# A change to a kernel

A Trainium2 kernel in Tile. Each change is traced through the code before it is run; then its result is given, and at the end why.

## The inputs

From the reference program:

~~~python
D_MODEL = 1024
BATCH = 1
SEQ = 256
DEPTH = 1
PLE_DIM = 256
HEAD_DIM = 64
D_MIX = D_MODEL
SB_HEADS = D_MIX // 2 // HEAD_DIM
RET_HEADS = D_MIX // 2 // HEAD_DIM
SB_WIDTH = SB_HEADS * HEAD_DIM
RET_WIDTH = RET_HEADS * HEAD_DIM
D_IN = 3 * SB_WIDTH + 4 * RET_WIDTH
Q_BLOCK = 128
RET_CHUNK = 128
ROPE_BASE = 10000.0
N_EXPERTS = 32
TOP_K = 4
D_EXPERT = D_MODEL
SWIGLU_LIMIT = 7.0
SWIGLU_ALPHA = 1.702
MOE_BLOCK = 128
EPS = 1e-6
GRID_W = 64
N_Q_HEADS = 8
N_KV_HEADS = 2
Q_PER_KV = N_Q_HEADS // N_KV_HEADS
ATTN_WIDTH = N_Q_HEADS * HEAD_DIM
KV_WIDTH = N_KV_HEADS * HEAD_DIM
ROPE_THETA = 10000.0
AXIAL_DIM = HEAD_DIM // 2
SSD_D_INNER = D_MODEL
SSD_HEADDIM = 64
SSD_HEADS = SSD_D_INNER // SSD_HEADDIM
SSD_GROUPS = 2
SSD_HEADS_PER_GROUP = SSD_HEADS // SSD_GROUPS
SSD_STATE = 128
CONV_K = 5
CHUNK = 128
CONV_CH = SSD_D_INNER + 2 * SSD_GROUPS * SSD_STATE
N_BRANCH = 2
D_FF = ((8 * D_MODEL // 3 + 255) // 256) * 256
D_IN_PROJ = sum(IN_SPLITS)
def setup_inputs(seed=0):
    out = dict(first_inputs(seed))
    for name, value in second_inputs(seed + 1).items():
        if name != "x":
            out[name + "_2"] = value
    return out
def setup_inputs(seed=0):
    import zlib
    import numpy as np
    out = dict(_drawn_inputs(seed))
    spreads = {}
    factors = {'sb_q_gain': 2.984,
     'b_up_gate': 4.549,
     'b_down': 5.169,
     'g_ple_norm': 8.0,
     'q_norm_2': 8.0,
     'k_norm_2': 8.0,
     'conv_b_2': 2.752}
    for name, (base, spread) in spreads.items():
        noise = np.random.default_rng([zlib.crc32(name.encode()), seed]).standard_normal(out[name].shape)
        drawn = base * np.exp(spread * noise) if base else spread * noise
        out[name] = __import__('jax').numpy.asarray(drawn.astype(out[name].dtype))
    for name, factor in factors.items():
        out[name] = (out[name] * factor).astype(out[name].dtype)
    return out
~~~

## The kernel

This version passes the check below. Parts that the changes do not touch are left out, as marked.

~~~python
import math
from contextlib import ExitStack
import numpy as np
import concourse.bass as bass
import concourse.tile as tile
from concourse import mybir
from concourse.masks import make_identity
F32 = mybir.dt.float32
F32R = mybir.dt.float32r
I32 = mybir.dt.int32
AF = mybir.ActivationFunctionType
ALU = mybir.AluOpType
AX = mybir.AxisListType
PSUM = bass.MemoryType.PSUM
P = 128
D = 1024
T = 256
EPS = 1e-6
NEG = -1e30
SLOTS = 64
CAP = 64
G = 4
STEPS1 = dict(qa=5.5, ka=11.36, decays=11, qb=17.5, columns=20, kb=20.15, stick=(12, 0.1), ret=(22.27, 1.1),
              gturn=(27, 0.95), gate=(27, 0.1))
STEPS2 = dict(rows=1.15, constants=1, rope=2, chain1=4.08, chain2=7.06, chain3=11.52, conv2=(6.1, 0.55), conv0=(10, 1.01), conv1=(14.0, 0.7),
              bt=12, cb=10.91, xs0=(15.01, 0), states0=17.5, xs1=(18.61, 0.57), k=(18, 0), kturn=21, q=(22.11, 0), qturn=(22.78, 0.65),
              decay=(16.69, 1.2), values=(20.5, 1), states1=29.3, attn=(23.87, 1.42), sigmoid0=(38, 0), gate=(35.49, 1.73),
# ... lines 28 to 31 left out
CW, CB, GMIX, GFFN, GPLE, G1PRE, G2PRE, GSSD, GNG, GNB = 0, 60, 72, 80, 88, 96, 104, 112, 120, 124
# ... lines 33 to 38 left out
def run(gen):
    for _ in gen:
        pass
def weave(steps, pieces, per=1):
    pieces = list(pieces)
    i = 0
    for gen in steps:
        for _ in gen:
            for _ in range(per):
                if pieces and pieces[0][0] <= i:
                    pieces.pop(0)[1]()
            i += 1
    for _, f in pieces:
# ... lines 52 to 62 left out
class Net:
    def __init__(self, tc, a, out, ctx):
        self.tc, self.nc, self.a, self.out, self.ctx = tc, tc.nc, a, out, ctx
        e = ctx.enter_context
        self.cp = e(tc.tile_pool(name="const", bufs=1))
# ... lines 68 to 75 left out
        self.sm = e(tc.tile_pool(name="small", bufs=2))
    def pool(self, es, name, bufs=1, **kw):
        return es.enter_context(self.tc.tile_pool(name=name, bufs=bufs, reuse_waits="tile", **kw))
# ... lines 79 to 90 left out
    def slot(self, w, n, pieces=1):
# ... lines 92 to 97 left out
        else:
            t = self.turn().rearrange("p i c f -> p (i c f)") if o[0] is self.ring else o[0].tile([P, 4096], F32, name="raw", tag=o[1])
            if pieces == 1:
# ... lines 101 to 105 left out
        for i, t in enumerate(ts):
# ... lines 107 to 118 left out
    def split(self, raw, c, n=512, kc=2):
        hi = self.wsp.tile([P, 2, 512], F32R, name="whi")
        lo = self.wsp.tile([P, 2, 512], F32R, name="wlo")
        self.hilo(hi[:, :kc, :n], lo[:, :kc, :n], raw[:, c:c + kc, :n])
        return hi, lo
# ... lines 124 to 127 left out
    def ahead_of(self, es, parts, feat, rms):
        raws = [self.chunk([w[half(i)] for w in parts]) for i in range(2)]
        units = [self.split(raws[0], 0)]
        def between(n):
            if n < 2:
                units.append(self.split(raws[n], 2 - 2 * n))
            else:
                self.r = rms()
        feat(between)
# ... lines 137 to 139 left out
    def lin(self, xh, xl, w, pool, ps, k0=0, nk=None, tag="lin", done=None, pre=(), last=None):
        nc = self.nc
        K, n = w.shape
        kn = K // P
        nk = nk or kn
        if not ps:
            ps.extend(pool.tile([P, 512], F32, name=f"ps_{tag}", tag=tag) for _ in range(2))
        units = []
        for c0 in range(0, kn, 4):
            kc = min(4, kn - c0)
            raw = pre[0][c0 // 4] if pre and c0 // 4 < len(pre[0]) else self.chunk([w[c0 * P:(c0 + kc) * P]])
            for c1 in range(0, kc, 2):
                units.append((k0 + c0 + c1, *(pre[1].pop(0) if pre and pre[1] else self.split(raw, c1, n))))
# ... lines 153 to 155 left out
                with ExitStack() as es:
                    for b in range(2):
                        xs = blk(b)
                        for k1, hi, lo in units:
                            for c in range(2):
                                k = k1 + c
                                nc.tensor.matmul(ps[b][:, :n], xh[:, k, xs], hi[:, c, :n], start=k == 0, stop=False)
                                nc.tensor.matmul(ps[b][:, :n], xh[:, k, xs], lo[:, c, :n], start=False, stop=False)
                                i = nc.tensor.matmul(ps[b][:, :n], xl[:, k, xs], hi[:, c, :n], start=False, stop=k == nk - 1)
# ... lines 165 to 172 left out
    def lin_t(self, xh, xl, parts, pool, tag="lin", done=None, pre=()):
        nc = self.nc
        nk = parts[0].shape[0] // P
        ps = [pool.tile([P, 2, T], F32, name=f"pt_{tag}", tag=tag) for _ in range(2)]
        for c0 in range(0, nk, 4):
            raw = pre[0][c0 // 4] if pre and c0 // 4 < len(pre[0]) else self.chunk([w[c0 * P:c0 * P + 512] for w in parts])
            for c1 in (0, 2):
                hi, lo = pre[1].pop(0) if pre and pre[1] else self.split(raw, c1)
                for c in range(2):
                    k = c0 + c1 + c
                    for j in range(4):
                        o = ps[j // 2][:, j % 2, :]
                        cs = blk(j)
                        nc.tensor.matmul(o, hi[:, c, cs], xh[:, k, :], start=k == 0 and j % 2 == 0, stop=False, skip_group_check=True)
                        nc.tensor.matmul(o, hi[:, c, cs], xl[:, k, :], start=False, stop=False, skip_group_check=True)
                        nc.tensor.matmul(o, lo[:, c, cs], xh[:, k, :], start=False, stop=k == nk - 1, skip_group_check=True)
# ... lines 189 to 191 left out
    def feat(self, x, gcol, hi, lo, pool, tag="m", between=None):
        for n in range(2):
            self.feat_half(x, gcol, hi, lo, pool, n, tag, between)
    def feat_half(self, x, gcol, hi, lo, pool, n, tag="m", between=None):
        nc = self.nc
        pools = pool if type(pool) is tuple else ((pool, tag),) * 2
        ps = [p.tile([P, 4, P], F32, name=f"tr_{t}", tag=t) for p, t in pools]
        for b in range(2):
            for c in range(4):
                nc.tensor.transpose(ps[b][:, c, :], x[:, b, blk(4 * n + c)], self.ident)
        with ExitStack() as es:
            if n == 1 and between:
                for ins in self.last:
                    es.enter_context(self.tc.issue_after(ins))
            for c in range(4):
                k = 4 * n + c
                g = self.gc[:, gcol + k:gcol + k + 1]
                for b in range(2):
                    i = nc.scalar.activation(hi[:, k, blk(b)], ps[b][:, c], AF.Copy, scale=g)
                    j = nc.vector.scalar_tensor_tensor(lo[:, k, blk(b)], ps[b][:, c], g, f32(hi[:, k, blk(b)]), ALU.mult, ALU.subtract)
                if c == PINC:
                    pin = i.ins, j.ins
                if between and (n, c) in BT:
                    with self.tc.issue_after(j.ins):
                        between(BT.index((n, c)))
        self.last, self.pin = (i.ins, j.ins), pin
# ... lines 218 to 237 left out
    def gain_row(self, ap, pool):
        nc = self.nc
        row = pool.tile([1, D], F32, name="growrow")
        nc.scalar.dma_start(row, ap)
        g = pool.tile([P, D], F32, name="growall")
        nc.gpsimd.partition_broadcast(g, row, channels=P)
# ... lines 244 to 255 left out
    def start(self):
        nc, cp, a = self.nc, self.cp, self.a
        nc.scalar.preload_act_table_set("natural_log_exp_and_others")
        self.xt = cp.tile([P, 2, D], F32, name="xt")
# ... lines 260 to 262 left out
        for n in range(2):
            for b in range(2):
                nc.sync.dma_start(self.xt[:, b, half(n)], a["x"][0][blk(b), half(n)])
# ... lines 266 to 269 left out
        self.raw1 = self.chunk([w[512:1024, 0:512]])
# ... lines 271 to 282 left out
    def columns(self, g8, pool, tag):
        ps = pool.tile([P, 8], F32, name="pvec8", tag=tag)
        self.nc.tensor.transpose(ps, g8, self.ident[:8, :8])
        self.nc.vector.tensor_copy(self.gc[:, GMIX:GMIX + 8], ps)
    def small_loads(self, pool):
# ... lines 288 to 309 left out
        for t, n in ((self.dtb, "dt_bias"), (self.alog, "a_log")):
            for i, d in enumerate("fb"):
                ap = a[f"{n}_{d}_2"]
                q.dma_start(t[:, i * 16:i * 16 + 16], bass.AP(tensor=ap.tensor, offset=ap.offset, ap=[[0, P], [1, 16]]))
        self.dskip = self.rows("d_skip_2", 16)
    def dma_start(self, out, in_):
        self.later.append(lambda: self.nc.sync.dma_start(out, in_))
    def more_columns(self, pool, tag):
        ps = pool.tile([P, P], F32, name="pvec", tag=tag)
        self.nc.tensor.transpose(ps, self.vec, self.ident)
        self.nc.vector.tensor_copy(self.gc[:, 0:GMIX], ps[:, 0:GMIX])
        self.nc.vector.tensor_copy(self.gc[:, GMIX + 8:], ps[:, GMIX + 8:])
        g = self.gc[:, GFFN:GFFN + 8].unsqueeze(2).to_broadcast([P, 8, 32])
        self.nc.gpsimd.tensor_tensor(self.wr, self.wr, g, op=ALU.mult)
    def trig(self, pool):
# ... lines 325 to 328 left out
        nc.gpsimd.iota(pi, pattern=[[0, 1]], base=0, channel_multiplier=1)
# ... lines 330 to 335 left out
        row = pool.tile([P, 2], F32, name="row")
        for b in range(2):
            nc.vector.tensor_scalar(row[:, b:b + 1], ge, 2.0 * b, None, ALU.add)
# ... lines 339 to 341 left out
        for i, v in enumerate(list(f1) + list(f2)):
            nc.gpsimd.memset(inv[:, i:i + 1], float(v))
        ang = pool.tile([P, 2, 64], F32, name="ang")
        for b in range(2):
            nc.vector.tensor_scalar(ang[:, b, 0:32], inv[:, 0:32], pos[:, b:b + 1], None, ALU.mult)
            nc.vector.tensor_scalar(ang[:, b, 32:48], inv[:, 32:48], row[:, b:b + 1], None, ALU.mult)
# ... lines 348 to 361 left out
        self.cos = cp.tile([P, 2, 64], F32, name="cos")
        nc.scalar.activation(self.sin, ang, AF.Sin)
        ca = pool.tile([P, 2, 64], F32, name="ca")
        nc.vector.scalar_tensor_tensor(ca, ang, -1.0, ang, ALU.mult, ALU.min)
        nc.vector.tensor_scalar(ca, ca, math.pi / 2, None, ALU.add)
        nc.scalar.activation(self.cos, ca, AF.Sin)
    def mixer(self, g8):
        nc, a, tc, xt = self.nc, self.a, self.tc, self.xt
        with ExitStack() as es:
# ... lines 371 to 384 stand in the diff
            for f in self.later[:6]:
                f()
            self.later = self.later[6:]
            r1 = self.rms(xt, p1.tile([P, 2], F32, name="r1"))
            w = a["w_in"][0]
            mh = p1.tile([P, 8, T], F32R, name="mixh")
            ml = p1.tile([P, 8, T], F32R, name="mixl")
            rope, K = {}, {}
            dv = self.big.tile([P, 2, 8, T], F32, name="dv", tag="g4")
# ... lines 394 to 411 left out
            def masks():
# ... lines 413 to 415 left out
                ntri = p1.tile([P, P], F32, name="ntri")
                nc.gpsimd.memset(ntri, -1.0)
                nc.gpsimd.affine_select(ntri, ntri, pattern=[[-1, P]], compare_op=ALU.is_ge, fill=0.0, base=0, channel_multiplier=1)
                nones = p1.tile([P, P], F32, name="nones")
                nc.gpsimd.memset(nones, -1.0)
# ... lines 421 to 424 left out
                K.update(bones=bones, ntri=ntri, nones=nones)
            def decays():
                dif_i = p2.tile([P, T], I32, name="dif_i", tag="gy2")
                nc.gpsimd.iota(dif_i, pattern=[[1, T]], base=0, channel_multiplier=-1)
                dif = p2.tile([P, T], F32, name="dif", tag="gy", bufs=4)
                nc.gpsimd.tensor_copy(dif, dif_i)
                nc.gpsimd.affine_select(dif, dif, pattern=[[1, T]], compare_op=ALU.is_ge, fill=-NEG, base=0, channel_multiplier=-1)
                dec = dv[:, 0]
                lg = np.log(np.float32(1.0) - np.float32(2.0) ** (np.float32(-5.0) - np.arange(8, dtype=np.float32)))
                for h in range(8):
                    nc.scalar.activation(dec[:, h, :], dif, AF.Exp, scale=float(lg[h]))
                K["dec"] = dec
            def group(col, done, **kw):
                return self.lin(xh, xl, w[:, half(col)], pl, [], done=done, **kw)
            def heads(rope_n, name, gc=None):
                q_ = []
                o = "qk".index(name[0]) * 4
                qT = turned["ab".index(name[1])][:, o:o + 4]
                def done(ps):
                    for b in range(2):
                        q = p2.tile([P, 8, 64], F32, name="hq", bufs=4)
                        nc.scalar.activation(q.rearrange("p h d -> p (h d)"), ps[b], AF.Copy, scale=r1[:, b:b + 1])
                        sq = p2.tile([P, 8, 64], F32, name="hsq")
                        nc.scalar.activation(sq.rearrange("p h d -> p (h d)"), ps[b], AF.Square, scale=r1[:, b:b + 1])
# ... lines 449 to 452 left out
                        if rope_n:
                            rc, rs = rope[rope_n]
                            sw = p2.tile([P, 8, 64], F32, name="hsq")
                            for hf in range(2):
                                s = slice(hf * 32, hf * 32 + 32)
                                o = slice((1 - hf) * 32, (1 - hf) * 32 + 32)
                                nc.vector.tensor_tensor(sw[:, :, s], q[:, :, o], rs[:, b, s].unsqueeze(1).to_broadcast([P, 8, 32]), op=ALU.mult)
                            nc.vector.tensor_tensor(q, q, rc[:, b, :].unsqueeze(1).to_broadcast([P, 8, 64]), op=ALU.mult)
                            nc.vector.tensor_tensor(q, q, sw, op=ALU.add)
# ... lines 462 to 468 stand in the diff
                            nc.scalar.activation(qT[:, :, blk(b)], pt, AF.Copy, scale=gc())
                        else:
                            nc.scalar.copy(qT[:, :, blk(b)], pt)
                return qT, done, turn
            vs = dv[:, 1].rearrange("p c t -> p (c t)").rearrange("p (i b f) -> p i b f", i=2, b=2)
            def plain(i, centre=False):
                v = vs[:, i]
                def done(ps):
                    for b in range(2):
                        nc.scalar.activation(v[:, b, :], ps[b], AF.Copy, scale=r1[:, b:b + 1])
                        if centre:
                            h = v[:, b, :].rearrange("p (h d) -> p h d", d=64)
                            m = self.sm.tile([P, 8], F32, name="hss")
                            nc.vector.tensor_reduce(m, h, AX.X, ALU.add)
# ... lines 483 to 500 stand in the diff
            qb, qb_done, qb_turn = heads("ret_q", "qb")
            kb, kb_done, kb_turn = heads("ret_k", "kb")
            vb, vb_done = plain(1, True)
            rg = p1.tile([P, 2, 512], F32, name="rg")
            def rg_done(ps):
                for b in range(2):
                    g = p2.tile([P, 512], F32, name="hq", bufs=4)
                    nc.scalar.activation(g, ps[b], AF.Copy, scale=r1[:, b:b + 1])
                    e = p2.tile([P, 512], F32, name="hsq")
                    nc.scalar.activation(e, g, AF.Abs)
                    nc.scalar.activation(e, e, AF.Exp, scale=-1.0)
                    nc.scalar.activation(e, e, AF.Ln, bias=1.0)
                    nc.vector.scalar_tensor_tensor(e, g, 0.0, e, ALU.min, ALU.subtract)
                    nc.scalar.activation(e, e, AF.Exp)
# ... lines 515 to 544 stand in the diff
                self.hilo(mh[:, c, :], ml[:, c, :], py)
            def stick(i):
                for f, c in ((stick1, i), (stick2, i - 1), (stick3, i - 2)):
                    if 0 <= c < 4:
# ... lines 549 to 564 stand in the diff
                y2 = p2.tile([P, T], F32, name="gy2")
                nc.scalar.activation(y2, py, AF.Square)
                pv = py_.tile([P, T], F32, name="pv", tag="y")
                nc.tensor.matmul(pv, K["bones"], y2, start=True, stop=True)
                nc.scalar.activation(y2, pv, AF.Ln, bias=self.epsc)
                nc.scalar.activation(y2, y2, AF.Exp, scale=-0.5)
                R["y2", c] = y2
            def ret4(c):
                y = p2.tile([P, T], F32, name="gy", bufs=4)
                nc.vector.tensor_tensor(y, R["py", c], R["y2", c], op=ALU.mult)
                nc.vector.tensor_scalar(y, y, self.gc[:, GNG + c:GNG + c + 1], self.gc[:, GNB + c:GNB + c + 1], ALU.mult, ALU.add)
                R["y", c] = y
            def gate_turn(i):
                pg = pl.tile([P, 2, T], F32, name="pg", tag="lin")
                for c in range(2):
                    for b in range(2):
                        nc.tensor.transpose(pg[:, c, blk(b)], rg[:, b, blk(2 * i + c)], self.ident)
                g = p2.tile([P, 2, T], F32, name="hq", bufs=4)
                nc.scalar.copy(g, pg)
                R["g", i] = g
            def ret5(c):
                y = R["y", c]
# ... lines 587 to 593 stand in the diff
            def wout(hf, done=None):
                for n in range(2):
                    yield from self.lin(mh, ml, a["w_out"][0][half(hf), half(n)], pl, po[n], k0=4 * hf, nk=8,
                                        done=(lambda ps, n=n: done(n, ps)) if done else None)
            def add(n, ps):
# ... lines 599 to 613 stand in the diff
            with ExitStack() as e1:
                for i, _ in enumerate(wout(1, add)):
                    if i == 1:
                        e1.enter_context(tc.issue_after(self.mm))
    def moe(self, stop=None):
        nc, a, tc, xt = self.nc, self.a, self.tc, self.xt
        NG = 32 // G
        with ExitStack() as es:
            b1 = self.pool(es, "moe1")
            hn = b1.tile([P, 2, D], F32, name="hn")
# ... lines 624 to 629 left out
            p_up = self.pool(es, "psup", 2, space=PSUM)
            p_h = self.pool(es, "psh", 2, space=PSUM)
            p_y = self.pool(es, "psy", 2, space=PSUM)
            p_m = self.pool(es, "psm", 2, space=PSUM)
# ... lines 634 to 639 left out
            S, SG, XST, CG, Y, H, U = {}, {}, {}, {}, {}, {}, {}
            extra = []
            flat = lambda t: t.rearrange("p e s -> p (e s)")
            def select(g):
                es_ = slice(g * G, g * G + G)
                S[g] = [b1.tile([P, G, SLOTS], F32, name=f"S{b}") for b in range(2)]
                SG[g] = [b1.tile([P, G, SLOTS], F32, name=f"SG{b}") for b in range(2)]
                XST[g] = (self.big if g % 2 else b1).tile([P, 8, G, SLOTS], F32, name="xst", tag="g3" if g % 2 else "xst")
                for b in range(2):
                    nc.vector.tensor_tensor(S[g][b], iota.unsqueeze(1).to_broadcast([P, G, SLOTS]),
                                            posm[:, b, es_].unsqueeze(2).to_broadcast([P, G, SLOTS]), op=ALU.is_equal)
            def select_gates(g):
                es_ = slice(g * G, g * G + G)
                for b in range(2):
                    nc.gpsimd.tensor_tensor(SG[g][b], S[g][b],
                                            gates[:, b, es_].unsqueeze(2).to_broadcast([P, G, SLOTS]), op=ALU.mult)
            def gather(g, k2):
                ps = p_m.tile([P, 2, G, SLOTS], F32, name="pg", tag="m")
                for kk in range(2):
                    for b in range(2):
                        nc.tensor.matmul(flat(ps[:, kk]), hn[:, b, blk(2 * k2 + kk)], flat(S[g][b]), start=b == 0 and kk == 0, stop=b == 1, skip_group_check=True)
# ... lines 661 to 666 left out
            def gather1(k):
                o = p_m.tile([P, G, SLOTS], F32, name="pg1", tag="m")
                for b in range(2):
                    nc.tensor.matmul(flat(o), hn[:, b, blk(k)], flat(S[0][b]), start=b == 0, stop=b == 1)
                turn_out(0, k, o, k % 2)
            def turn_out(g, k, o, on):
# ... lines 673 to 675 left out
                else:
                    nc.scalar.activation(x, o, AF.Copy, scale=gain)
# ... lines 678 to 685 left out
            def normed(n):
                o = lambda b: hn[:, b, half(n)].rearrange("t (j c p) -> t j c p", j=2, c=2)
                i = lambda b: xt[:, b, half(n)].rearrange("t (j p c) -> t j c p", j=2, c=2)
                nc.scalar.activation(o(0), i(0), AF.Copy, scale=r[:, 0:1])
                nc.gpsimd.tensor_scalar(o(1), i(1), r[:, 1:2], 0.0, ALU.mult, ALU.add)
            def up(ex, ahead=None):
                xst, i = XST[ex // G], ex % G
                ps = [p_up.tile([P, 512], F32, name="pu") for _ in range(2)]
                for k in range(8):
# ... lines 695 to 699 left out
                    for j in range(2):
                        for q in range(2):
                            nc.tensor.matmul(ps[j][q * 64:q * 64 + 64], xst[:, k, i], raw[:, half(2 * q + j)], start=k == 0, stop=k == 7, skip_group_check=True)
# ... lines 703 to 708 left out
            def act(ex):
                u = U.pop(ex)
                hT = b1.tile([P, 8, SLOTS], F32, name="hT31", tag="xst") if ex == 31 else b2.tile([P, 8, SLOTS], F32, name="hT")
                for j in range(2):
# ... lines 713 to 721 left out
                    nc.scalar.activation(sg, gl, AF.Sigmoid, scale=1.702)
# ... lines 723 to 726 left out
            def down(ex):
                hT = H.pop(ex)
                py = p_y.tile([P, 512], F32, name="py", tag="y")
                for k in range(8):
                    if k % 4 == 0:
                        raw = self.slot(a["w_down"][0, ex][k * P:k * P + 512], 4, 2 if ex == 31 and k else 1)
                    for n in range(2):
                        i = nc.tensor.matmul(py[n * 64:n * 64 + 64], hT[:, k], raw[k % 4][:, half(n)], start=k == 0, stop=k == 7, skip_group_check=True)
# ... lines 735 to 739 left out
                nc.scalar.copy(y[:, 0], py[0:64])
                nc.vector.tensor_copy(y[:, 1], py[64:128])
            def combine(c, last=False):
                for n in range(2):
                    for b in range(2):
# ... lines 745 to 747 left out
                        s = xt[:, b, half(n)]
                        nc.vector.tensor_tensor(s, s, po, op=ALU.add)
            with tc.manual_schedule(engines={mybir.EngineType.PE, mybir.EngineType.SP}):
# ... lines 751 to 761 left out
                for ex in range(1, 32):
                    g, i = ex // G, ex % G
                    if ex == 20:
                        self.retire = lambda: extra.append(self.ple_proj(p_m, gates))
# ... lines 766 to 798 left out
    def ple_proj(self, p_m, gates):
        nc, a, xt = self.nc, self.a, self.xt
# ... lines 801 to 810 left out
        def steps():
# ... lines 812 to 830 left out
            for n in range(2):
                for b in range(2):
                    po = p_m.tile([P, 512], F32, name="pbd", tag="m")
                    nc.tensor.matmul(po, gT[:, blk(b)], bd[:, half(n)], start=True, stop=True)
                    s = xt[:, b, half(n)]
# ... lines 836 to 838 left out
    def more_tokens(self, flag, posm, gates, hn, b1, ring3, p_up, p_m):
        nc, a, tc, xt = self.nc, self.a, self.tc, self.xt
        more = nc.values_load(flag[0:1, 0:1], min_val=0, max_val=1)
        with tc.If(more > 0, label="more"):
# ... lines 843 to 855 left out
            with tc.For_i(0, 32, 1) as ev:
# ... lines 857 to 862 left out
                for f in range(8):
                    v = []
                    for i in range(2):
                        wt = ring3.tile([P, 8, P], F32, name="wtf", tag="r0")
                        for c in range(2):
                            nc.sync.dma_start(wt[:, c::2], wu[:, :, c, blk(8 * i + f)])
                        ps = p_up.tile([P, T], F32, name="pf", tag="pu")
                        for k in range(8):
                            nc.tensor.matmul(ps, wt[:, k], xT[:, k], start=k == 0, stop=k == 7)
                        t = b1.tile([P, T], F32, name="hf", tag=("S1", "SG1")[i])
                        nc.vector.tensor_scalar(t, ps, bc[:, 8 * i + f:8 * i + f + 1], 7.0, ALU.add, ALU.min)
                        v.append(t)
                    nc.scalar.activation(ha[:, f], v[0], AF.Sigmoid, scale=1.702)
# ... lines 876 to 878 left out
                for n in range(2):
                    pb = [p_m.tile([P, 512], F32, name="pfd", tag="m") for _ in range(2)]
                    for k in range(8):
                        if k % 2 == 0:
                            wt = ring3.tile([P, 2, 512], F32, name="wdf", tag="r0")
                            nc.sync.dma_start(wt, wd[:, k:k + 2, half(n)])
                        for b in range(2):
                            nc.tensor.matmul(pb[b], ha[:, k, blk(b)], wt[:, k % 2], start=k == 0, stop=k == 7)
                    for b in range(2):
                        nc.vector.scalar_tensor_tensor(xt[:, b, half(n)], pb[b], gc[:, b:b + 1], xt[:, b, half(n)], ALU.mult, ALU.add)
    def turn_half(self, n, pool, tag):
        if n == 0:
            self.rT = self.big.tile([P, 8, T], F32, name="rT", tag="g3")
            self.ss = self.sm.tile([P, 2, 2], F32, name="ss4")
        for b in range(2):
            self.turn_quarter(n, b, pool, tag)
    def turn_quarter(self, n, b, pool, tag, both=False):
        nc, xt = self.nc, self.xt
        nc.scalar.activation(self.junk, xt[:, b, half(n)], AF.Square, accum_out=self.ss[:, b, n:n + 1])
        ps = pool.tile([P, 4, P], F32, name="ptr", tag=tag)
        for c in range(4):
            nc.tensor.transpose(ps[:, c, :], xt[:, b, blk(4 * n + c)], self.ident)
# ... lines 901 to 904 left out
    def route(self, b1, b2, p_h, p_y, p_m, gates, posm, iota, bT, flag):
        nc, a, tc, xt = self.nc, self.a, self.tc, self.xt
        with ExitStack() as es:
            pl = self.pool(es, "route")
# ... lines 909 to 911 left out
            nc.gpsimd.iota(io_i, pattern=[[1, SLOTS]], base=1, channel_multiplier=0)
# ... lines 913 to 916 left out
            nc.gpsimd.affine_select(ustr, self.ones, pattern=[[1, P]], compare_op=ALU.is_gt, fill=0.0, base=0, channel_multiplier=-1)
# ... lines 918 to 923 left out
            if self.rT is None:
                self.turn_half(0, p_y, "y")
# ... lines 926 to 928 left out
            def logits(n, b):
                for j in range(4):
                    k = 4 * n + j
                    nc.tensor.matmul(p4[j * 32:j * 32 + 32, blk(b)], self.wr[:, k], rT[:, k, blk(b)], start=n == 0 and b == 0, stop=n == 1, skip_group_check=True)
# ... lines 933 to 944 left out
            for b in range(2):
                nc.tensor.matmul(pr[:, b], l4[:, blk(b)], id4, start=b == 0, stop=True, skip_group_check=True)
            ex = gt
            m8 = pl.tile([P, 2, 8], F32, name="m8")
            cg = pl.tile([P, 2], F32, name="cgt")
# ... lines 950 to 954 left out
            nc.vector.tensor_tensor(gt, lg, wide(m8[:, :, 3:4]), op=ALU.is_gt)
# ... lines 956 to 970 left out
            nc.tensor.matmul(pp[:, 1], self.ones, sel[:, 0], start=False, stop=True, skip_group_check=True)
            nc.vector.scalar_tensor_tensor(posm, pp, 1.0, sel, ALU.add, ALU.mult)
            yield r
            nm = pl.tile([P, 2], F32, name="nm")
            sm = pl.tile([P, 2], F32, name="smx")
            nc.vector.tensor_scalar(nm, m8[:, :, 0], -1.0, None, ALU.mult)
            for b in range(2):
                nc.scalar.activation(ex[:, b], lg[:, b], AF.Exp, bias=nm[:, b:b + 1])
# ... lines 979 to 982 left out
            m = pl.tile([P, 1], F32, name="om")
# ... lines 984 to 987 left out
            mr = pl.tile([1, 1], F32, name="omr")
# ... lines 989 to 991 left out
    def ple(self, pools):
        nc, a, xt = self.nc, self.a, self.xt
        p1, p2, pw, pm = pools
        skipped = [self.turn()[:, 0, 0, 0:1] for _ in range(2)]
# ... lines 996 to 998 left out
        xh, xl = xhl[:, 0], xhl[:, 1]
        w = a["w_ple_gate"][0]
        def done(n, ps):
            for b in range(2):
                gt = p2.tile([P, 512], F32, name="gt", tag="hT")
                s = xt[:, b, half(n)]
                nc.scalar.activation(gt, ps[b], AF.Sigmoid, scale=r[:, b:b + 1])
                nc.vector.tensor_tensor(gt, gt, self.pj[:, b, half(n)], op=ALU.mult)
                nc.vector.tensor_tensor(s, s, gt, op=ALU.add)
        with ExitStack() as es:
            r, pre = self.ahead_of(es, [w[:, half(0)]], lambda f: self.feat(xt, GPLE, xh, xl, pm, between=f),
                                   lambda: self.rms(xt, p1.tile([P, 2], F32, name="rple", tag="rple")))
            for t in skipped:
                nc.gpsimd.tensor_copy(t, r[:, 0:1])
            for n, (pool, tag) in enumerate(pw):
                run(self.lin(xh, xl, w[:, half(n)], pool, [], tag=tag, done=lambda ps, n=n: done(n, ps), pre=() if n else pre))
    def broadcast_rows(self, r, pool, p2, pm, name, tag="m"):
        nc = self.nc
        dg = p2.tile([P, 2, P], F32, name="diag", tag="t1", bufs=4)
# ... lines 1018 to 1022 left out
        R = pool.tile([P, T], F32, name=name)
# ... lines 1024 to 1029 left out
    def post_norm(self, grow, tiles):
        nc, xt = self.nc, self.xt
# ... lines 1032 to 1050 left out
    def mixer2(self):
        nc, a, tc, xt = self.nc, self.a, self.tc, self.xt
        with ExitStack() as es:
# ... lines 1054 to 1056 left out
            py_ = self.pool(es, "psyD", 1, space=PSUM)
            pm = self.pool(es, "psmD", 4, space=PSUM)
# ... lines 1059 to 1061 left out
            xh = p1.tile([P, 8, T], F32R, name="xh", tag="xh")
            xl = p1.tile([P, 8, T], F32R, name="xl", tag="xl")
            ss = self.squares(xt, 0, self.sm.tile([P, 2, 2], F32, name="ss4"))
            r, pre = self.ahead_of(es, [w[:, 2816:3328]], lambda f: self.feat(xt, G1PRE, xh, xl, pm, between=f),
# ... lines 1066 to 1084 left out
                at = p1.tile([64, 4, P], F32R, name="at")
# ... lines 1086 to 1122 left out
                nc.vector.tensor_tensor(o, ps, K["R"].unsqueeze(1).to_broadcast([P, 2, T]), op=ALU.mult)
# ... lines 1124 to 1162 left out
            bias = p1.tile([P, 2, 2, 16], F32, name="bias")
# ... lines 1164 to 1181 left out
            def chain1():
                tc.keep_in_program_order(nc.scalar.preload_act_table_set("natural_log_exp_and_others"))
                pt = pm.tile([P, 2, 32], F32, name="pdt", tag="m")
# ... lines 1185 to 1188 left out
                t = p2.tile([P, 4, 2, 32], F32, name="sp", tag="t1", bufs=4)
# ... lines 1190 to 1228 left out
            qT = p1.tile([P, 4, T], F32, name="qT", tag="qT")
            kT = p1.tile([P, 2, T], F32, name="kT")
            vt = p1.tile([P, 2, P], F32, name="vt")
            Q = {}
            def qk_done(name, n):
                def done(ps):
                    for b in range(2):
                        kw = dict(tag="t2", bufs=5) if name == "q" else {}
# ... lines 1237 to 1264 left out
            def q_turn(b):
                pt = pm.tile([P, 4, P], F32, name="pqt", tag="m")
# ... lines 1267 to 1269 left out
            def k_turn():
                pt = pm.tile([P, 2, T], F32, name="pkt", tag="m")
# ... lines 1272 to 1313 left out
            def values(c):
                gg = c // 4
                py = py_.tile([P, 2, T], F32, name="py", tag="y")
# ... lines 1317 to 1329 left out
            def scores(h):
                i, c, kv = h % 2, h // 2, h // 4
                hs = slice(i * 64, i * 64 + 64)
                ps = pm.tile([P, 2, T], F32, name="psc", tag="m")
                for b in range(2):
                    nc.tensor.matmul(ps[:, b], qT[hs, c, blk(b)], kT[hs, kv, :], start=True, stop=True)
                mx = self.sm.tile([P, 2], F32, name="mx")
                nc.vector.tensor_reduce(mx, ps, AX.X, ALU.max)
                nc.vector.tensor_scalar(mx, mx, -0.125, None, ALU.mult)
                pr = p2.tile([P, 2, T], F32, name="prob", tag="E", bufs=4)
                sm = self.sm.tile([P, 2], F32, name="smm")
                for b in range(2):
                    with exps():
                        K["exp"] = nc.scalar.activation(pr[:, b], ps[:, b], AF.Exp, bias=mx[:, b:b + 1], scale=0.125, accum_out=sm[:, b:b + 1])
                nc.vector.reciprocal(sm, sm)
                for b in range(2):
                    nc.scalar.activation(pr[:, b], pr[:, b], AF.Copy, scale=sm[:, b:b + 1])
                Q["p", h] = pr
            def probs(h):
                pr = Q.pop(("p", h))
                pt = pm.tile([P, 2, T], F32, name="ptp2", tag="m")
# ... lines 1351 to 1382 left out
            Y = []
# ... lines 1384 to 1400 left out
            def sum_y(c):
                if c == 0:
                    pss[0] = py_.tile([P, 512], F32, name="pss", tag="y")
                for b in range(2):
                    nc.tensor.matmul(pss[0][:, b:b + 1], Q["y2", c][:, blk(b)], ones[:, 0:1], start=c == 0 and b == 0, stop=c == 7,
                                     skip_group_check=True)
# ... lines 1407 to 1439 left out
            S = STEPS2
            row = lambda n, i: S[n][0] + S[n][1] * i
            pieces = [at(S["rows"], scale_rows), at(S["constants"], constants), at(S["rope"], rope_tables),
# ... lines 1443 to 1466 left out
    def ffn2(self, out=None):
        nc, a, xt = self.nc, self.a, self.xt
        F = 2816
        with ExitStack() as es:
# ... lines 1471 to 1473 left out
            pm = self.pool(es, "psmE", 4, space=PSUM)
            xh = p1.tile([P, 8, T], F32R, name="xh")
            xl = p1.tile([P, 8, T], F32R, name="xl")
            w = a["w_gate_up_2"][0]
            cols = lambda i: [w[:, i * 256:i * 256 + 256], w[:, F + i * 256:F + i * 256 + 256]]
            r, pre = self.ahead_of(es, cols(0), lambda f: self.feat(xt, G2PRE, xh, xl, pm, between=f), lambda: self.rms(xt))
# ... lines 1480 to 1488 left out
                    nc.vector.tensor_tensor(t[j], ps[j], K["R"], op=ALU.mult)
# ... lines 1490 to 1508 left out
            net.big = es.enter_context(tc.tile_pool(name="big", bufs=1))
# ... lines 1510 to 1559 left out
~~~

## The check

Each version is built for the chip and then run in the instruction-level simulator with its race detector on. The run must end, and the outputs must be finite and agree with the reference within bounds. A version can fail by a data race, a semaphore race, a deadlock, NaN or inf, wrong values, a read of memory that it has not written, or a refusal by the build. The simulator fills memory that was never written with NaN and refuses most reads of bytes that still belong to an earlier tile. Tile gives a tile its slot at its first write; tiles of one tag take their slots in the order in which the code first writes them, while other ready work may be reordered; a deadlock over slots is found when the kernel is built.

## Change 1, to the kernel above

~~~diff
--- before.py
+++ after.py
@@ -371,14 +371,14 @@
             p1 = self.pool(es, "mixA")
             p2 = self.pool(es, "mixB", 2)
             pl = self.pool(es, "pslin", 4, space=PSUM)
-            pm = self.pool(es, "psmisc", 3, space=PSUM)
-            py_ = self.pool(es, "psturn", 1, space=PSUM)
+            pz = self.pool(es, "psz", 1, space=PSUM)
+            py_ = self.pool(es, "psturn", 2, space=PSUM)
             self.columns(g8, py_, "y")
             xhl = self.big.tile([P, 2, 8, T], F32R, name="xh", tag="g0")
             xh, xl = xhl[:, 0], xhl[:, 1]
-            self.feat_half(xt, GMIX, xh, xl, ((pm, "m"), (pm, "m")), 0)
+            self.feat_half(xt, GMIX, xh, xl, ((pl, "lin"), (pl, "lin")), 0)
             pre = [self.raw0, self.raw1], [self.split(self.raw0, 2 * n) for n in range(2)]
-            self.feat_half(xt, GMIX, xh, xl, ((pm, "m"), (py_, "y")), 1, between=lambda i: pre[1].append(self.split(self.raw1, 0)))
+            self.feat_half(xt, GMIX, xh, xl, ((py_, "y"), (py_, "y")), 1, between=lambda i: pre[1].append(self.split(self.raw1, 0)))
             for ins in self.pin:
                 es.enter_context(tc.issue_after(ins))
             self.small_loads(p2)
@@ -462,7 +462,7 @@
                         q_.append(q)
                 def turn():
                     for b in range(2):
-                        pt = pm.tile([P, 4, P], F32, name="pt", tag="m")
+                        pt = py_.tile([P, 4, P], F32, name="pt", tag="y")
                         for c in range(4):
                             nc.tensor.transpose(pt[:, c, :], q_[b][:, 2 * c:2 * c + 2, :].rearrange("p h d -> p (h d)"), self.ident)
                         if gc is not None:
@@ -483,18 +483,18 @@
                             nc.vector.scalar_tensor_tensor(h, m.unsqueeze(2).to_broadcast([P, 8, 64]), -1.0 / 64, h, ALU.mult, ALU.add)
                 return v, done
             def scores(kT, qT, c):
-                zs = [pm.tile([P, 512], F32, name="z", tag="m") for _ in range(2)]
+                z = pz.tile([P, 2, 512], F32, name="z", tag="z")
                 hs = [slice(i * 64, i * 64 + 64) for i in range(2)]
                 for i in range(2):
-                    nc.tensor.matmul(zs[i][:, 0:256], kT[hs[i], c, 0:P], qT[hs[i], c, :], start=True, stop=True)
+                    nc.tensor.matmul(z[:, i, 0:256], kT[hs[i], c, 0:P], qT[hs[i], c, :], start=True, stop=True)
                 for i in range(2):
-                    nc.tensor.matmul(zs[i][:, 256:384], kT[hs[i], c, P:T], qT[hs[i], c, P:T], start=False, stop=True, skip_group_check=True)
-                return zs
+                    nc.tensor.matmul(z[:, i, 256:384], kT[hs[i], c, P:T], qT[hs[i], c, P:T], start=False, stop=True, skip_group_check=True)
+                return z
             def values(v, wt, c, py):
                 for n, (o, s) in enumerate(((slice(0, T), slice(0, T)), (slice(P, T), slice(T, 3 * P)))):
                     for i in (1, 0):
                         h = 2 * c + i
-                        nc.tensor.matmul(py[i * 64:i * 64 + 64, o], v[:, n, h * 64:h * 64 + 64], wt[i][:, s], start=n == 0, stop=n == 1)
+                        nc.tensor.matmul(py[i * 64:i * 64 + 64, o], v[:, n, h * 64:h * 64 + 64], wt[:, i, s], start=n == 0, stop=n == 1)
             qa, qa_done, qa_turn = heads(None, "qa", lambda: K["gq8"])
             ka, ka_done, ka_turn = heads(None, "ka", lambda: self.gcol["sb_k"])
             va, va_done = plain(0)
@@ -515,30 +515,29 @@
                     nc.vector.tensor_tensor(rg[:, b, :], g, e, op=ALU.mult)
             S = {}
             def causal(t):
-                t = t.rearrange("p (a q) -> p a q", q=P)[:, 0:3:2, :]
-                nc.gpsimd.affine_select(t, t, pattern=[[0, 2], [1, P]], compare_op=ALU.is_gt, fill=0.0, base=0, channel_multiplier=-1)
+                for i in range(2):
+                    v = t[:, i].rearrange("p (a q) -> p a q", q=P)[:, 0:3:2, :]
+                    nc.gpsimd.affine_select(v, v, pattern=[[0, 2], [1, P]], compare_op=ALU.is_gt, fill=0.0, base=0, channel_multiplier=-1)
             def stick1(c):
-                S[c] = []
-                for z in scores(ka, qa, c):
-                    sp = p2.tile([P, 384], F32, name="sp", bufs=3)
-                    nc.scalar.activation(sp, z[:, 0:384], AF.Abs)
-                    nc.scalar.activation(sp, sp, AF.Exp, scale=-1.0)
-                    nc.scalar.activation(sp, sp, AF.Ln, bias=1.0)
-                    nc.vector.scalar_tensor_tensor(sp, z[:, 0:384], 0.0, sp, ALU.max, ALU.add)
-                    causal(sp)
-                    S[c].append((z, sp))
+                z = scores(ka, qa, c)
+                sp = p2.tile([P, 2, 384], F32, name="sp", bufs=1)
+                nc.scalar.activation(sp, z[:, :, 0:384], AF.Abs)
+                nc.scalar.activation(sp, sp, AF.Exp, scale=-1.0)
+                nc.scalar.activation(sp, sp, AF.Ln, bias=1.0)
+                nc.vector.scalar_tensor_tensor(sp, z[:, :, 0:384], 0.0, sp, ALU.max, ALU.add)
+                causal(sp)
+                S[c] = (z, sp)
             def stick2(c):
-                wts = []
+                z, sp = S[c]
                 kw = dict(start=False, stop=True, skip_group_check=True)
-                for z, sp in S[c]:
-                    nc.tensor.matmul(z[:, 0:256], K["ntri"], sp[:, 0:256], **kw)
-                    nc.tensor.matmul(z[:, P:T], K["nones"], sp[:, 256:384], **kw)
-                    nc.tensor.matmul(z[:, 256:384], K["ntri"], sp[:, 256:384], **kw)
-                    wt = p2.tile([P, 384], F32, name="wt", bufs=4)
-                    nc.scalar.activation(wt, z[:, 0:384], AF.Exp)
-                    causal(wt)
-                    wts.append(wt)
-                S[c] = wts
+                for i in (1, 0):
+                    nc.tensor.matmul(z[:, i, 0:256], K["ntri"], sp[:, i, 0:256], **kw)
+                    nc.tensor.matmul(z[:, i, 256:384], K["ntri"], sp[:, i, 256:384], **kw)
+                    nc.tensor.matmul(z[:, i, P:T], K["nones"], sp[:, i, 256:384], **kw)
+                wt = p2.tile([P, 2, 384], F32, name="wt", bufs=2)
+                nc.scalar.activation(wt, z[:, :, 0:384], AF.Exp)
+                causal(wt)
+                S[c] = wt
             def stick3(c):
                 py = py_.tile([P, T], F32, name="py", tag="y")
                 values(va, S.pop(c), c, py)
@@ -549,16 +548,14 @@
                         f(c)
             R = {}
             def ret1(c):
-                dec = K["dec"]
-                R[c] = []
-                for i, z in enumerate(scores(kb, qb, c)):
-                    h = 2 * c + i
-                    wt = p2.tile([P, 384], F32, name="wt", bufs=4)
-                    nc.vector.tensor_tensor(wt[:, 0:256], z[:, 0:256], dec[:, h, :], op=ALU.mult)
-                    nc.vector.tensor_tensor(wt[:, 256:384], z[:, 256:384], dec[:, h, 0:P], op=ALU.mult)
-                    R[c].append(wt)
+                dec = K["dec"][:, 2 * c:2 * c + 2]
+                z = scores(kb, qb, c)
+                wt = p2.tile([P, 2, 384], F32, name="wt", bufs=2)
+                nc.vector.tensor_tensor(wt[:, :, 0:256], z[:, :, 0:256], dec, op=ALU.mult)
+                nc.vector.tensor_tensor(wt[:, :, 256:384], z[:, :, 256:384], dec[:, :, 0:P], op=ALU.mult)
+                R[c] = wt
             def ret2(c):
-                R["py", c] = pm.tile([P, T], F32, name="py", tag="m")
+                R["py", c] = py_.tile([P, T], F32, name="py", tag="y")
                 values(vb, R.pop(c), c, R["py", c])
             def ret3(c):
                 py = R["py", c]
@@ -587,7 +584,7 @@
                 nc.vector.tensor_tensor(y, y, R["g", c // 2][:, c % 2], op=ALU.mult)
                 self.hilo(mh[:, 4 + c, :], ml[:, 4 + c, :], y)
             def ret(i):
-                for k, f in enumerate((ret1, ret2, ret3, ret4)):
+                for k, f in ((0, ret1), (2, ret3), (2, ret4), (1, ret2)):
                     if 0 <= i - k < 4:
                         f(i - k)
             po = [[], []]
@@ -599,15 +596,15 @@
                 for b in range(2):
                     nc.vector.tensor_tensor(xt[:, b, half(n)], xt[:, b, half(n)], ps[b], op=ALU.add)
                 if n == 0:
-                    self.turn_half(0, pm, "m")
+                    self.turn_half(0, py_, "y")
             t = STEPS1
             row = lambda n, i: t[n][0] + t[n][1] * i
             pieces = [(0, masks), (1, rope_tables), (t["qa"], qa_turn), (t["ka"], ka_turn), (t["decays"], decays), (t["qb"], qb_turn),
                       (t["columns"], lambda: self.more_columns(py_, "y")), (t["kb"], kb_turn)]
             pieces += [(row("stick", i), lambda i=i: stick(i)) for i in range(6)]
-            pieces += [(row("ret", i), lambda i=i: ret(i)) for i in range(7)]
+            pieces += [(row("ret", i), lambda i=i: ret(i)) for i in range(6)]
             pieces += [(row("gturn", i), lambda i=i: gate_turn(i)) for i in range(2)]
-            pieces += [(max(row("ret", c + 4), row("gate", c)), lambda c=c: ret5(c)) for c in range(4)]
+            pieces += [(max(row("ret", c + 3), row("gate", c), row("gturn", c // 2) + 0.01), lambda c=c: ret5(c)) for c in range(4)]
             pieces.sort(key=lambda p: p[0])
             weave([group(0, qa_done, pre=pre), group(1, ka_done, pre=(self.raws, [])), group(2, va_done), group(3, qb_done), group(4, kb_done),
                    group(5, vb_done), group(6, rg_done), wout(0)], pieces, per=20)
~~~

### Trace

1. The diff, hunk by hunk.
 - Pools: `pm` ("psmisc", 3) goes; `pz` ("psz", 1) arrives; `py_` grows from 1 to 2. The first `feat_half` uses tag "lin" twice, the second tag "y" twice.
 - `turn`: `pt` moves to `py_`, tag "y".
 - `scores`: two one-bank tiles become one `z` [P, 2, 512]. `values` reads `wt[:, i, s]`.
 - `causal`, `stick1`, `stick2`: paired tiles; `sp` has bufs=1, `wt` bufs=2; the last two matmuls per `i` swap order.
 - `ret1`, `ret2`: paired `wt`; `py` goes to tag "y".
 - `ret`: order is ret1, ret3, ret4, ret2, with ret3 and ret4 both at lag 2.
 - `add`: `turn_half(0, py_, "y")`. Pieces: 6 ret rows, and new rows for `ret5`.

2. PSUM space. `z` is 2*512*4 = 4096 B, two banks. `pl` has 4 banks, `pz` 2 and `py_` 2: 8 of 8, as before (4+3+1). In SBUF, `sp` goes from 3*1536 = 4608 B to 3072 B; `wt` stays at 4*1536 = 2*3072 = 6144 B. Space does not grow.

3. `feat_half`. Half 0 takes two "lin" slots of four, each [P,4,P] = 2048 B, one bank. Group 0 takes two more, and group 1 reuses those of half 0 after its activation and `scalar_tensor_tensor` reads. Half 1 takes two "y" slots; one was used by `columns`, whose `tensor_copy` into `gc` releases it. That copy waits on nothing in half 1. The heads' `pt` tiles hold one bank each until the copy to `qT`, so two slots circulate freely.

4. `scores` and the written bits. `z[:, 0]` is one bank and `z[:, 1]` the next. The matmul on 0:256 has `start=True` and clears its own bank; the one on 256:384 has `start=False` and overwrites, since those bits are clear. Could the start for i=1 clear bits of i=0? The zero region is one 2 KiB bank, so it cannot. The two heads sit in row groups 0:64 and 64:128. The Trainium skill's PSUM page forbids two row tiles in one bank at once; here they target different banks, as the separate tiles did.

5. `stick1` operands. ScalarE reads `z[:, :, 0:384]`, shape [P,2,384], outer step 512 fp32, crossing into a second bank. Is that legal? The Trainium skill's advanced-details page says TRN2 can read several PSUM banks with one instruction. VectorE has one PSUM input (`z`) and one SBUF input (`sp`), both [P,2,384]. Columns 384:512 are never written and never read.

6. `causal`. `t[:, i]` is [P,384], rearranged to [P,3,128], and `0:3:2` takes blocks 0 and 2: the same view as before, once per head. GpSimd touches only SBUF tiles `sp` and `wt`.

7. `stick2`. All three products per head accumulate onto set bits in columns 0:384: `ntri` on 0:256, `ntri` on 256:384, `nones` on 128:256. The sums are the same terms. The Exp reads `z` after both heads' matmuls, through tile dependencies.

8. Slots of `z` and `sp` with bufs=1. `stick(1)` traces `stick1(1)` before `stick2(0)`. Does z(1) wait on z(0) while z(0)'s last use waits behind z(1)? z(0) is released after `stick2(0)`: its matmuls and the Exp. These need z(0), sp(0), the masks and a `wt` slot, none of which comes from z(1) or sp(1). Slots are given at first write, and first writes of the same tag keep code order; the `stick2(0)` matmuls, which are no first write of "z" and need nothing from z(1) or sp(1), may be scheduled ahead of `stick1(1)`. The printed `manual_schedule` for PE is in `moe`, not here. The same holds for sp(1), and for the middle trip z(2) against `stick2(1)`; trip 4 makes no new `z`. The later ret z(0) follows `stick2(3)`. Some lines in `lin` (153 to 155, 165 to 172) are left out; what edges they add is not visible.

9. `wt`, bufs=2. In `stick(2)`, wt(1) is written and then `stick3(0)` reads wt(0). In `stick(3)`, wt(2) takes wt(0)'s slot while wt(1) still lives: two live. In ret, wt(i) is written in `ret1(i)` and wt(i-1) is read in `ret2(i-1)` in the same call; two slots again, and wt(i-2) was already consumed.

10. Tag "y" in ret, two slots. `ret(1)`: py(0). `ret(2)`: pv(0) fills the second slot; Square and `ret4(0)` read py(0), Ln reads pv(0); then `ret2(1)` writes py(1). Had ret2 stayed before ret3, py(0), py(1) and pv(0) would need three slots in a cycle. The new tuple puts ret2 last, so no more than two are live. Last trip: `ret(5)` runs ret3(3) and ret4(3), needing pv(3) beside py(3). Do other "y" users cut in? `stick` ends at 12.5, `columns` is at 20, `kb` at 20.15, `ret` runs 22.27 to 27.77, and `turn_half` comes in `wout(1, add)` afterwards. None does.

11. `ret1` values. `K["dec"][:, 2*c:2*c+2]` is [P,2,256], heads 2c and 2c+1, matching `z[:, i]`. `dec[:, :, 0:P]` is [P,2,128] against z's 256:384. The same head numbering appears in `values`, `h = 2 * c + i`. The rows of `decays` (11) precede 22.27.

12. `ret5` rows. c=0: max(25.57, 27, 27.01) = 27.01, after `gate_turn(0)` at 27. c=1: 27.1. c=2: max(27.77, 27.2, 27.96) = 27.96, after `gate_turn(1)` at 27.95. c=3: 28.87, after `ret(5)` at 27.77. So `R["y", c]` and `R["g", c // 2]` exist each time. Tag "gy" has four slots for y(0..3), and y(3) comes after the older decay tile is done. `weave` drains remaining pieces before `wout(1)` reads `mh` 4..7. The "lin" order is unchanged from `gate_turn` onward: pg(1) comes before the second pair of `po`.

13. The name `pm`. Printed uses inside `mixer` all change: feat_half, `pt`, `zs`, ret2's `py`, `add`. `masks` and the rope lines are partly left out, and no verdict is built on them.

14. Weighing. No certain fault appears. The riskiest access is z(1)'s first write with bufs=1, traced before z(0)'s last accumulation; it closes because `stick2(0)` needs nothing from z(1) or sp(1) and may be scheduled first. Next is the two-slot "y" tag, closed by `((0, ret1), (2, ret3), (2, ret4), (1, ret2))`. The forecast is a pass, with a slot deadlock as the main residual risk.

Verdict before the run: it passes the check (chance of passing: 86 in 100).

### Result

The version passed the check. It also gave the right result on a Trainium2 chip.

## Why change 1 passed

A near version deadlocked:

~~~text
DeadlockException: Deadlock detected!
Tile pv_1131 (needed by I-1132, InstMatmult from kernel.py::565) is waiting for a slot of tag 'y' of pool 'psturn' (bufs=2); all of that tag's slots are held by py_1095, py_1124.
Tile raw_1685 (needed by I-1686, InstDMACopy from kernel.py::102) is waiting for a slot of tag 'g4' of pool 'big' (bufs=1); all of that tag's slots are held by dv_216.
Tile whi_1400 (needed by I-1402, InstTensorCopy from kernel.py::125) is waiting for a slot of tag 'whi' (without tag= or offset=, a tile's tag is its name) of pool 'wsplit' (bufs=3); all of that tag's slots are held by whi_1333, whi_1349, whi_1384.
[cut]
~~~

From that version to this one:

~~~diff
--- before.py
+++ after.py
@@ -585,5 +585,5 @@
                 self.hilo(mh[:, 4 + c, :], ml[:, 4 + c, :], y)
             def ret(i):
-                for k, f in enumerate((ret1, ret2, ret3, ret4)):
+                for k, f in ((0, ret1), (2, ret3), (2, ret4), (1, ret2)):
                     if 0 <= i - k < 4:
                         f(i - k)
@@ -603,7 +603,7 @@
                       (t["columns"], lambda: self.more_columns(py_, "y")), (t["kb"], kb_turn)]
             pieces += [(row("stick", i), lambda i=i: stick(i)) for i in range(6)]
-            pieces += [(row("ret", i), lambda i=i: ret(i)) for i in range(7)]
+            pieces += [(row("ret", i), lambda i=i: ret(i)) for i in range(6)]
             pieces += [(row("gturn", i), lambda i=i: gate_turn(i)) for i in range(2)]
-            pieces += [(max(row("ret", c + 4), row("gate", c)), lambda c=c: ret5(c)) for c in range(4)]
+            pieces += [(max(row("ret", c + 3), row("gate", c), row("gturn", c // 2) + 0.01), lambda c=c: ret5(c)) for c in range(4)]
             pieces.sort(key=lambda p: p[0])
             weave([group(0, qa_done, pre=pre), group(1, ka_done, pre=(self.raws, [])), group(2, va_done), group(3, qb_done), group(4, kb_done),
~~~

The place where the near version broke is tag "y", which now has two slots and serves both `R["py", c]` and `pv`. `py` of c stays live from `ret2(c)` until `ret4(c)` reads it, and `ret4(c)` needs `R["y2", c]`, which is computed from `pv`. In the passing version `for k, f in ((0, ret1), (2, ret3), (2, ret4), (1, ret2))` writes `pv` of c and takes in `ret4(c)` before the next `py` asks for a slot, so at most two tiles are needed.

The near version used `enumerate((ret1, ret2, ret3, ret4))`. In `ret(2)`, `ret2(1)` took the second slot before `ret3(0)` asked for `pv`, while `ret4(0)` came only in `ret(3)`. The message shows this: `pv_1131` waits on tag 'y' with both slots held by `py_1095` and `py_1124`, likely `py` of c=0 and c=1. The first is freed only by work that needs `pv`. The waits on `dv_216` and the `whi` tiles are likely downstream.

The second hunk follows from the new lag: `ret4(3)` now falls in `ret(5)`, so six rows suffice. The rule that decides, first writes of one tag in code order, is the checker's stated rule; the message shows the resulting cycle. The chip result is also right.

The trace in hindsight. The forecast was right. Step 10 decided it: it named `py(0)`, `py(1)` and `pv(0)` as three tiles for two slots and closed this with the new tuple, exactly the near version's cycle. Step 14 ranked the `z` slot with bufs=1 above tag "y"; the near run failed on "y". The pass settles the doubts over `z`, `sp` and the omitted lines of `lin` in step 8, and over `pm` in step 13, as far as the build goes. Step 12's order of `pg` and the second `po` pair rested on the omitted yields of `lin`. Its rows recount as 27.01, 27.1, 27.96 and 28.87.

To carry over. When tiles with different lifetimes are merged under one tag with fewer slots, list their first writes in code order and check that, each time the slots are full, the last use of at least one tile holding a slot needs no tile first written later.
